# A change to a kernel

A Trainium2 kernel in Tile. Each change is traced through the code before it is run; then its result is given, and at the end why.

## The inputs

From the reference program:

~~~python
D_MODEL = 1024
BATCH = 1
SEQ = 512
DEPTH = 2
A_HEADS = 4
A_KDIM = 128
A_VDIM = 128
A_CHUNK = 64
B_GROUPS = 4
B_GDIM = 128
B_CHUNK = 128
C_QHEADS = 8
C_KVHEADS = 2
C_HDIM = 64
C_WINDOW = 128
C_BLOCK = 128
ROPE_THETA = 500000.0
ROPE_DIM = C_HDIM // 4
N_BRANCH = 3
D_FF = 4 * D_MODEL
EPS = 1e-6
A_KW = A_HEADS * A_KDIM
A_VW = A_HEADS * A_VDIM
B_W = B_GROUPS * B_GDIM
C_QW = C_QHEADS * C_HDIM
C_KVW = C_KVHEADS * C_HDIM
BRANCH_W = A_VW
SPLIT_SIZES = (A_KW, A_VW, A_KW, A_KW, A_VW, B_W, B_W, C_QW, C_KVW, C_KVW, N_BRANCH * D_MODEL)
D_IN = sum(SPLIT_SIZES)
kernel_name = 'hybrid_hgrn2_gmlp_swa_encoder'
_drawn_inputs = setup_inputs
def setup_inputs(seed: int = 0) -> dict:
    key = jax.random.key(seed)
    ks = jax.random.split(key, 14)
    f32 = jnp.float32
    def nrm(k, shape, scale):
        return jax.random.normal(k, shape, f32) * scale
    return {
        'x': nrm(ks[0], (BATCH, SEQ, D_MODEL), 1.0),
        'w_in': nrm(ks[1], (DEPTH, D_MODEL, D_IN), D_MODEL ** -0.5),
        'ln1': 1.0 + nrm(ks[2], (DEPTH, D_MODEL), 0.02),
        'lb_logits': nrm(ks[3], (DEPTH, 2, A_KW), 0.5),
        'a_norm': 1.0 + nrm(ks[4], (DEPTH, A_VDIM), 0.02),
        'w_s': nrm(ks[5], (DEPTH, B_GROUPS, B_CHUNK, B_CHUNK), B_CHUNK ** -0.5),
        'b_s': 1.0 + nrm(ks[6], (DEPTH, B_GROUPS, B_CHUNK), 0.1),
        'sink': nrm(ks[7], (DEPTH, C_QHEADS), 0.5),
        'w_br': nrm(ks[8], (DEPTH, N_BRANCH, BRANCH_W, D_MODEL), BRANCH_W ** -0.5),
        'w_out': nrm(ks[9], (DEPTH, D_MODEL, D_MODEL), D_MODEL ** -0.5),
        'ln2': 1.0 + nrm(ks[10], (DEPTH, D_MODEL), 0.02),
        'w_up': nrm(ks[11], (DEPTH, D_MODEL, D_FF), D_MODEL ** -0.5),
        'w_down': nrm(ks[12], (DEPTH, D_FF, D_MODEL), D_FF ** -0.5),
        'final_norm': 1.0 + nrm(ks[13], (D_MODEL,), 0.02),
    }
def setup_inputs(seed=0):
    import zlib
    import numpy as np
    out = dict(_drawn_inputs(seed))
    spreads = {}
    factors = {}
    for name, (base, spread) in spreads.items():
        noise = np.random.default_rng([zlib.crc32(name.encode()), seed]).standard_normal(out[name].shape)
        drawn = base * np.exp(spread * noise) if base else spread * noise
        out[name] = jnp.asarray(drawn.astype(out[name].dtype))
    for name, factor in factors.items():
        out[name] = (out[name] * factor).astype(out[name].dtype)
    return out
~~~

## The kernel

This version passes the check below. Parts that the changes do not touch are left out, as marked.

~~~python
import contextlib
import math
import numpy as np
import concourse.bass as bass
from concourse import mybir
F32 = mybir.dt.float32
F32R = mybir.dt.float32r
U8 = mybir.dt.uint8
AF = mybir.ActivationFunctionType
ALU = mybir.AluOpType
P = 128
S = 512
D = 1024
KT = D // P
DEPTH = 2
NH = 4
EPS = 1e-6
CW = 1024
GA = 0.044715
GC = 0.7978845608028654
NEG = -3.0e38
LEVELS = [1, 2, 4, 8, 16, 32, 64]
A_Q, A_I, A_FF, A_FB, A_G, B_U, B_V = [i * 512 for i in range(7)]
C_Q, C_K, C_V, G_Z = 3584, 4096, 4224, 4352
def ap_of(t, off, dims):
    return bass.AP(tensor=t.tensor, offset=t.offset + off, ap=[t.ap[0]] + dims)
def pairs(t, off=0):
    return ap_of(t, off, [[1, S // 2], [S // 2, 2]])
def by_two(pt):
    return pt.rearrange("p (a b) -> p a b", b=2)
def natural(t):
    return t.rearrange("p (a b) -> p a b", a=2)
def sorted_(pt):
    return ap_of(pt, 0, [[1, 2], [2, S // 2]])
def _chunk_keys():
    res = []
    for l in range(DEPTH):
        res += [(l, "bu", i) for i in range(4)]
        res += [(l, "f", 0, 0), (l, "f", 0, 1), (l, "q", 0)]
        res += [(l, "un", u, q, i) for u in range(4) for q in range(4) for i in range(2)]
        for h in range(1, NH):
            res += [(l, "f", h, 0), (l, "f", h, 1), (l, "q", h)]
        res += [(l, "ck"), (l, "cv")] + [(l, "cq", j) for j in range(4)]
        res += [(l, "yb", a) for a in range(4)]
        res += [(l, "ag", h) for h in range(NH)]
        res += [(l, "y", br, fl, i) for br in (2, 0) for fl in range(2) for i in range(2)]
        res += [(l, "wo", fl, i) for fl in range(2) for i in range(4)]
        for qd in range(4):
            res += [(l, "up", qd, q, i) for q in range(4) for i in range(2)]
            res += [(l, "dn", qd, q, i) for q in range(4) for i in range(2)]
    return res
CHUNK = {k: i for i, k in enumerate(_chunk_keys())}
SUMMED = [("f", 1, 1), ("q", 1), ("ck",), ("cv",), ("cq", 0), ("cq", 1), ("cq", 2), ("f", 2, 0), ("f", 2, 1), ("q", 2), ("cq", 3)]
TOGETHER = []
def trunk(tc, x0v, xT, xt, ws, fnb, bsb, snk, wst, rope, cmask, amask, ident, out):
    nc = tc.nc
    ctr = [0]
    pools = []
    def pool(**kw):
        p = tc.tile_pool(**kw)
        pools.append(p)
        return p.__enter__()
    cst = pool(name="cst", bufs=1)
    sb = pool(name="sb", bufs=1)
    pad = pool(name="pad", bufs=1)
    ps = pool(name="ps", bufs=4, space=bass.MemoryType.PSUM)
    dram = pool(name="dram", bufs=1, space=bass.MemoryType.DRAM)
    SLOTS = {"x": 16, "l": 8, "l2": 4, "tv": 8, "rb": 1, "jk": 1,
             "xs": 16, "zt": 6,
             "yh": 8,
             "q": 2, "a": 3, "ao": 1, "g": 2, "ch": 7,
             "yi": 16, "th": 4, "mg": 4,
             "h": 26, "u": 4}
    HOME = {t: p for p, ts in {"G": ("xs", "zt"), "Y1": ("yh",), "br": ("q", "a", "ao", "g", "ch"), "Y2": ("yi", "th", "mg"), "mlp": ("h", "u")}.items() for t in ts}
    part = {}
    BANKS = {"m": 2, "a": 2, "c": 2, "s": 2}
    GROUPS = (("m", "m", "c", "c"), ("a", "a", "s", "s"))
    WR, WB, NZ, NCT, NSM = 3, 3, 3, 4, 3
    WQ = {"t3": 4, "b21": 2, "b22": 2}
    def nm(s):
        ctr[0] += 1
        return f"{s}_{ctr[0]}"
    def T(tag, name, dt=F32):
        where = part[HOME[tag]] if tag in HOME else sb
        return where.tile([P, S], dt, tag=tag, bufs=SLOTS[tag], name=nm(name))
    def begin(which):
        part[which] = pool(name=nm(which), bufs=1)
    def end(which):
        del part[which]
        pools.pop().__exit__(None, None, None)
    z4 = [None, 0]
    def Z4(name):
        z4[:] = [sb.tile([P, 4, S], F32, tag="z4", bufs=1, name=nm(name)), 0]
        return z4[0]
    def Z():
        z4[1] += 1
        return z4[0][:, (z4[1] - 1) % 4]
    def Z2(name):
        return part["br"].tile([P, 2, S], F32, tag="z2", bufs=NZ, name=nm(name))
    def SM(tag, w):
        return pad.tile([P, w], F32, tag="sm_" + tag, bufs=4 if tag == "lb" else NSM, name=nm(tag))
    def CT(name):
        return part["br"].tile([P, 3 * P], F32, tag="ct", bufs=NCT, name=nm(name))
    def KD(name):
        return part["br"].tile([P, 3 * P], F32, tag="kd", bufs=2, name=nm(name))
    def PT(tag, name):
        return ps.tile([P, S], F32, tag="p_" + tag, bufs=BANKS[tag], name=nm(name))
    boost = [False]
    def hp():
        return tc.high_priority() if boost[0] else contextlib.nullcontext()
    class later:
        def __init__(self, n):
            self.n = n
        def __enter__(self):
            tc.cur_priority += self.n
        def __exit__(self, *e):
            tc.cur_priority -= self.n
    cnt = [0]
    def const(src, shape, dt=F32, name=None, q=nc.sync):
        t = cst.tile(shape, dt, name=name)
        q.dma_start(t, src)
        return t
    with hp():
        x0v_t = const(x0v, [P, 58 + S], name="x0v_t")
    vec_t = x0v_t[:, 0:58]
    warm = T("jk", "warm", F32R)[:, 0:P]
    nc.vector.memset(warm.bitcast(F32), 0.0)
    wp = PT("s", "warm")
    for _ in range(10):
        nc.tensor.matmul(wp.rearrange("p (a b) -> p a b", a=4), warm, ap_of(warm, 0, [[0, 4], [1, P]]), start=True, stop=True)
    ones_t = cst.tile([P, 1], F32, name="ones_t")
    nc.vector.memset(ones_t, 1.0)
    onep_t = cst.tile([P, 1], F32, name="onep_t")
    nc.vector.memset(onep_t, 1.0)
    mhalf_t = cst.tile([P, 4], F32, name="mhalf_t")
    nc.vector.memset(mhalf_t, -0.5)
    pad_t = pad.tile([P, 120], F32, name="pad_t")
    nc.vector.memset(pad_t, 0.0)
    nc.scalar.activation(pad_t[:, 1:2], pad_t[:, 0:1], AF.Square)
    def ln_ap(which, l, kt):
        c = {"ln1": 0, "ln2": 16, "fn": 32}[which] + (l * 8 if which != "fn" else 0) + kt
        return vec_t[:, c:c + 1]
    def anorm_ap(l):
        return vec_t[:, 40 + l:41 + l]
    ready = {}
    last_w = [None]
    last_u = [None]
    def wload(*key):
        if key in ready:
            return ready.pop(key)
        with hp():
            raw = sb.tile([P, CW], F32, tag="wr", bufs=WR, name=nm("wr"))
            with tc.issue_after(last_u[0].ins) if key[:3] == (0, "f", 1) else contextlib.nullcontext():
                last_w[0] = nc.sync.dma_start(raw, ws[CHUNK[key]])
            return wsplit(raw, CHUNK[key] if key[1:] in SUMMED else None)
    def W(tag):
        return part["wt" if tag == "t3" else "wq"].tile([P, CW], F32, tag=tag, bufs=WQ[tag], name=nm(tag))
    class Unit:
        def __init__(self, *key, behind=None):
            self.key, self.t, self.behind = key, {}, behind
        def chunk(self, q, i):
            return ws[CHUNK[self.key + (q, i)]]
        def load(self, what):
            q = {"b11": 0, "t3": 1, "b22": 2, "b21": 3}[what]
            tag = what if what != "b11" else "t3" if self.key[1] == "un" else "wr"
            ts = self.t[what] = []
            for i in range(2):
                t = W(tag) if tag != "wr" else sb.tile([P, CW], F32, tag="wr", bufs=WR, name=nm("wr"))
                with hp(), tc.issue_after(self.behind[0].ins) if self.behind and what == "t3" else contextlib.nullcontext():
                    d = nc.sync.dma_start(t, self.chunk(q, i))
                    if self.key == (0, "un", 0):
                        last_u[0] = d
                ts.append(t)
            if what == "t3":
                self.add("t3", 2)
        def add(self, what, q):
            with hp():
                for i in range(2):
                    with tc.issue_after(self.behind[0].ins) if self.behind else contextlib.nullcontext():
                        nc.gpsimd.dma_start(self.t[what][i], self.chunk(q, i), accum_op=ALU.add)
    def whl():
        return (sb.tile([P, CW], F32R, tag="wh", bufs=WB, name=nm("wh")),
                sb.tile([P, CW], F32R, tag="wl", bufs=WB, name=nm("wl")))
    cast_i, sub_i, halves_i, third = [None], [None], [None], [None]
    def wsplit(raw, chunk=None):
        hi, lo = whl()
        cast_i[0] = nc.scalar.copy(hi, raw)
        if chunk is not None:
            nc.scalar.activation(lo, hi.bitcast(F32), AF.Copy, scale=-1.0)
            nc.gpsimd.dma_start(lo, ws[chunk].bitcast(F32R), accum_op=ALU.add)
            return hi, lo
        sub_i[0] = nc.vector.tensor_tensor(lo, raw, hi.bitcast(F32), ALU.subtract)
        return hi, lo
    def mm3(pt, whi, wlo, xhi, xlo, first, last):
        o, xh, xl = by_two(pt), pairs(xhi), pairs(xlo)
        nc.tensor.matmul(o, whi, xh, start=first, stop=False)
        nc.tensor.matmul(o, whi, xl, start=False, stop=False)
        return nc.tensor.matmul(o, wlo, xh, start=False, stop=last)
    def proj_part(xs, pt, w, ks):
        hi, lo = w
        for k in ks:
            c = slice(k * P, (k + 1) * P)
            i = mm3(pt, hi[:, c], lo[:, c], xs[k][0], xs[k][1], k == 0, k == KT - 1)
        return i
    def proj(xs, name, *key, bank="m"):
        return proj_w(xs, name, wload(*key), bank=bank, late=key[1:] in SUMMED)
    def proj_w(xs, name, w, koff=0, bank="m", late=False):
        hi, lo = w
        pt = PT(bank, name)
        if late:
            o = by_two(pt)
            for k, x in enumerate(xs):
                for y in x:
                    nc.tensor.matmul(o, hi[:, k * P:(k + 1) * P], pairs(y), start=k == 0 and y is x[0], stop=False)
            for k, x in enumerate(xs):
                nc.tensor.matmul(o, lo[:, k * P:(k + 1) * P], pairs(x[0]), start=False, stop=k == len(xs) - 1)
            return pt
        for k, x in enumerate(xs):
            c = slice((koff + k) * P, (koff + k + 1) * P)
            mm3(pt, hi[:, c], lo[:, c], x[0], x[1], k == 0, k == len(xs) - 1)
        return pt
    def proj_four(xs, name, *key):
        pts = [PT(tag, name) for tag in ("m", "m", "a", "a")]
        for i in range(4):
            hi, lo = wload(*key, i)
            for k2 in range(2):
                k = 2 * i + k2
                for f in range(4):
                    c = slice(k2 * S + f * P, k2 * S + (f + 1) * P)
                    mm3(pts[f], hi[:, c], lo[:, c], xs[k][0], xs[k][1], k == 0, k == KT - 1)
        return pts
    def proj_tok(xs, name, key, group, mid=None):
        pts = [PT(tag, name) for tag in GROUPS[group]]
        nk = len(xs)
        for i in range(nk // 2):
            hi, lo = wload(*key, i)
            for k2 in range(2):
                k = 2 * i + k2
                h, l_ = pairs(hi, k2 * S), pairs(lo, k2 * S)
                turned = mid() if mid and k == nk // 2 - 1 else None
                for t in range(4):
                    tt = slice(t * P, (t + 1) * P)
                    xh, xl = xs[k][0][:, tt], xs[k][1][:, tt]
                    o = by_two(pts[t])
                    with tc.issue_after(turned.ins) if turned else contextlib.nullcontext():
                        nc.tensor.matmul(o, xh, h, start=k == 0, stop=False)
                    nc.tensor.matmul(o, xl, h, start=False, stop=False)
                    nc.tensor.matmul(o, xh, l_, start=False, stop=k == nk - 1)
        return pts
    def split(src, hi, lo, scale=None):
        if scale is None:
            halves_i[0] = nc.scalar.copy(hi, src)
            return nc.vector.tensor_tensor(lo, src, hi.bitcast(F32), ALU.subtract)
        else:
            nc.scalar.activation(hi, src, AF.Copy, scale=scale)
            return nc.vector.scalar_tensor_tensor(lo, src, scale, hi.bitcast(F32), ALU.mult, ALU.subtract)
    def rstd_c(pt, n):
        w = pt.shape[1]
        t = SM("ms", 4)[:, 0:w]
        nc.vector.tensor_scalar(t, pt, 1.0 / n, EPS, ALU.mult, ALU.add)
        r = SM("rs", 4)[:, 0:w]
        nc.gpsimd.tensor_tensor(r, t, mhalf_t[:, 0:w], ALU.pow)
        return r
    def bcast(c):
        pt = PT("s", "bc")
        for j in range(4):
            nc.tensor.matmul(pt[:, j * P:(j + 1) * P], ap_of(c, j, [[0, P]]), id_t, start=True, stop=True)
        return pt
# ... lines 269 to 288 left out
    def norm_tok(which, l, xr, put=None, unit=1.0):
# ... lines 290 to 292 left out
        def add(t, fl):
            j = T("jk", "jk")
            return nc.scalar.activation(j, xr[t][fl], AF.Square, scale=unit, accum_out=n.ss[:, t * 2 + fl:t * 2 + fl + 1])
        def turn(fl, ts, banks="ssss"):
# ... lines 297 to 317 left out
        def end():
            s = SM("s4", 4)
            nc.vector.tensor_tensor(s, ap_of(n.ss, 0, [[2, 4]]), ap_of(n.ss, 1, [[2, 4]]), ALU.add)
            n.rc = rstd_c(s, D)
        n.add, n.turn, n.end = add, turn, end
        return n
    def norm_rows(n):
        pt = bcast(n.rc)
        n.rb = T("rb", "rb")
        nc.scalar.copy(n.rb, pt)
    HT = 2 * P
    def two(pr, i):
        return tuple(x[:, i * HT:(i + 1) * HT] for x in pr)
    def left_sums(new, h, u, v):
        V = nc.vector
        a11, a21, a12, a22 = u[:, 0:HT], u[:, HT:], v[:, 0:HT], v[:, HT:]
        sb_ = part["G"].tile([P, 2, HT], F32, tag="sf", bufs=2, name=nm("sf"))
        V.tensor_tensor(sb_[:, 0], a11, a21, ALU.subtract)
        sa = part["G"].tile([P, 2, HT], F32, tag="sf", bufs=2, name=nm("sf"))
# ... lines 337 to 344 left out
    def left_x(n):
        res = []
        for k in range(4):
            h = {1: two(n.xs[k], 0), 2: two(n.xs[k + 4], 0), 4: two(n.xs[k + 4], 1)}
            left_sums(lambda: T("xs", "xs", F32R), h, n.xf[k], n.xf[k + 4])
            res.append(h)
        return res
    READ = {2: "P12", 7: "P7", 6: "P16", 5: "P165", 3: "P1653", 4: "P74"}
    LOADS = {("up", "dn"): {7: "t3", 2: "b21", 5: "b11", 3: "b22"}, ("dn", "un"): {7: "b11", 2: "b21", 4: "t3", 3: "b22"},
             ("un", "un"): {5: "b11", 2: "b21", 4: "t3", 3: "b22"}}
    LOADS["dn", "up"] = LOADS["up", "dn"]
    def block_products(unit, chain, product, on, nxt=None, order=(1, 7, 6, 2, 5, 4, 3), between=None, inner=None, ahead={}, apart=False, marks=(), apart_sums=False):
# ... lines 357 to 365 left out
        def open_(tag):
            banks[tag] = [PT(tag, "blk" + tag) for _ in range(2)]
        for n in order:
# ... lines 369 to 371 left out
            raw = w[{1: "b11", 2: "b21", 7: "t3", 6: "t3", 5: "b11", 3: "b22", 4: "t3"}[n]]
            pts, hl = banks[tag], []
            tail = apart and n == order[-1]
            if n in ahead:
                with hp():
                    ahead[n]()
            for s_ in range(2):
# ... lines 379 to 387 left out
                if not tail:
                    with tc.issue_after(turned.ins) if turned else contextlib.nullcontext():
                        for p in range(2):
                            mm = product(n, pts[p], p, (2 * s_, 2 * s_ + 1), hl[s_], n in (1, 7))
                turned = between(mm) if between and n == 1 and s_ == 0 else None
            with hp():
# ... lines 394 to 406 left out
            for p in range(2):
                if tail:
                    with tc.issue_after(mm.ins) if p else contextlib.nullcontext():
                        for s_ in range(2):
                            mm = product(n, pts[p], p, (2 * s_, 2 * s_ + 1), hl[s_], False)
                with hp():
                    if n == 1:
                        if p == 0:
                            open_("m")
                        nc.scalar.copy(banks["m"][p], pts[p])
                    else:
                        on(READ[n], p, pts[p])
    def by_token(hs):
        def product(n, pt, p, ks, hl, start):
            t = slice(p * P, (p + 1) * P)
            for k in ks:
                xh, xl = hs[k][n]
                c = (k % 2) * S
                o, h, l_ = by_two(pt), pairs(hl[0], c), pairs(hl[1], c)
                nc.tensor.matmul(o, xh[:, t], h, start=start and k == 0, stop=False, skip_group_check=True)
                nc.tensor.matmul(o, xl[:, t], h, start=False, stop=False, skip_group_check=True)
                i = nc.tensor.matmul(o, xh[:, t], l_, start=False, stop=k == 3, skip_group_check=True)
            return i
        return product
    def down(qd, unit, nxt, hs, ahead, xr, r2, nr2, done, last, marks):
        V = nc.vector
        def on(which, p, pt):
            if which == "P1":
                return
            t, fl, sign = {"P12": (p, 0, 1), "P16": (2 + p, 0, 1), "P7": (2 + p, 1, -1),
                           "P165": (2 + p, 1, -1), "P74": (2 + p, 0, 1), "P1653": (p, 1, -1)}[which]
            r = r2 if sign > 0 else nr2
            V.scalar_tensor_tensor(xr[t][fl], pt, r[:, t:t + 1], xr[t][fl], ALU.mult, ALU.add)
            if qd == 3 and which in ("P12", "P165", "P74", "P1653"):
                done(t, fl)
        block_products(unit, "s", by_token(hs), on, nxt, ahead=ahead, apart=last and qd == 3, marks=marks)
    def up(unit, nxt, xo, between=None, ahead={}):
        V, A = nc.vector, nc.scalar
        u = {}
        hs = [{} for _ in range(4)]
        def product(n, pt, p, ks, hl, start):
            for k in ks:
                xh, xl = (ap_of(x, 0, [[1, P], [P, 2]]) for x in xo[k][n])
                for j in range(2):
                    c = (k % 2) * S + (2 * p + j) * P
                    c = slice(c, c + P)
                    o = by_two(pt[:, j * HT:(j + 1) * HT])
                    nc.tensor.matmul(o, hl[0][:, c], xh, start=start and k + j == 0, stop=False, skip_group_check=True)
                    nc.tensor.matmul(o, hl[0][:, c], xl, start=False, stop=False, skip_group_check=True)
                    i = nc.tensor.matmul(o, hl[1][:, c], xh, start=False, stop=k == 3, skip_group_check=True)
            return i
        def nat(t):
            return t.rearrange("p (j a b) -> p j a b", j=2, a=2)
        def srt(pt):
            return ap_of(pt, 0, [[HT, 2], [1, 2], [2, P]])
        def fresh():
            return T("h", "sh", F32R), T("h", "sl", F32R)
        first = []
        def half(which, p, src):
            hi, lo = first[p] if which == 1 else fresh()
            i = split(src, hi, lo)
            for j in range(2):
                c = slice(j * HT, (j + 1) * HT)
                hs[2 * p + j][which] = hi[:, c], lo[:, c]
            return i
        def square(t):
            A.activation(t, t, AF.Square)
# ... lines 474 to 507 left out
        def late(n):
            for p in range(2):
                if n == 3:
                    V.scalar_tensor_tensor(u[12, p], u[12, p], -1.0, u[11, p], ALU.mult, ALU.subtract)
                half(n, p, u[12, p] if n in (2, 3) else u[22, p])
# ... lines 513 to 515 left out
    def lower_bounds():
        a, b = vec_t[:, 42:50], vec_t[:, 50:58]
        V = nc.vector
# ... lines 519 to 539 left out
        l1p = cst.tile([P, 8], F32, name="l1p")
        V.tensor_tensor(l1p, g, z, ALU.add)
        lbc = cst.tile([P, 8], F32, name="lbc")
        V.tensor_scalar(lbc, lb, 1e-38, None, ALU.max)
        return l1p, lbc
    waiting, at_copy = [], [None]
    def a_gates(l, h, z2, lbs):
        ex = part["br"].tile([P, 4, S], F32, tag="ex", bufs=1, name=nm("ex")) if h % 2 else Z4("ex")
# ... lines 548 to 584 left out
            def logs():
                nc.scalar.activation(ex, ex, AF.Ln)
                nc.vector.tensor_tensor(lf2, lf2, kl2, ALU.subtract)
                for d in range(2):
                    nc.vector.scalar_tensor_tensor(ex[:, 2 * d], ex[:, 2 * d], -1.0, e[d], ALU.mult, ALU.subtract)
# ... lines 590 to 594 left out
    def a_head(l, h, ex, q, vt, oa):
        at = part["br"].tile([P, 4, P], F32, tag="at", bufs=2, name=nm("at"))
        diag = at[:, :, 0:32]
        def attn(k_, q_, w, other):
            pt = PT("a", "at")
            TOGETHER.append(([], True))
            for st in range(4):
                for r in range(0, P, w):
                    k0 = st * P + r
                    q0 = st * P + (r ^ w if other else r)
                    i = nc.tensor.matmul(pt[r:r + w, st * w:(st + 1) * w], k_(k0, w), q_(q0, w), start=True, stop=True, tile_position=(0, r), skip_group_check=True)
                    TOGETHER[-1][0].append(i.ins.name)
            return pt[:, 0:4 * w].rearrange("p (a b) -> p a b", a=4)
        def put(pt, mi):
            nc.vector.copy_predicated(diag, ap_of(amask_t, mi * 32, [[0, 4], [1, 32]]), pt)
        X, R, Y, PP = 0, S, 2 * S, 3 * S
        nc.scalar.activation(ex, ex, AF.Exp)
        qq = part["br"].tile([P, 2, S], F32, tag="qq", bufs=2, name=nm("qq"))
# ... lines 613 to 615 left out
        def plain(t):
            return lambda c0, w: t[:, c0:c0 + w]
        for li, L in enumerate(LEVELS):
            nb = 256 // L
            def turns(t, gap):
                def cols(c0, w):
                    if w <= L:
                        return ap_of(t, c0 + (c0 // L % 2) * gap, [[1, w]])
                    return ap_of(t, c0, [[2 * L, w // (2 * L)], [gap + L, 2], [1, L]])
                return cols
# ... lines 626 to 650 left out
        for dr, (ko, qo) in enumerate(((0, P), (P, 0))):
# ... lines 652 to 659 left out
            st_ = part["br"].tile([P, 3, P], F32, tag="st", bufs=2, name=nm("st"))
# ... lines 661 to 691 left out
        on = T("l", "on")
        nc.scalar.activation(on, pt, AF.Copy, scale=anorm_ap(l))
        oa.append(on)
        yield
    def steps(run, n):
        for _ in range(n):
            with hp():
                next(run)
    def overlap(run, tail, side, between):
        for i in range(len(LEVELS)):
            steps(run, 1)
            if i < 4:
                steps(tail, 1)
            if i:
                next(side, None)
            if i in between:
                between[i]()
# ... lines 709 to 712 left out
    def x_load(k):
        t = T("l", "x")
        with hp():
            nc.sync.dma_start(t, xT[:, k])
        x0.append(t)
# ... lines 718 to 721 left out
    raw, hi, lo = sb.tile([P, CW], F32, tag="wr", bufs=WR, name=nm("wr")), *whl()
# ... lines 723 to 751 left out
    xspill = dram.tile([P, 4, D], F32, name="xspill")
    thd = dram.tile([P, 12, D], F32, name="thd")
    mbd = dram.tile([P, 4, D], F32, name="mbd")
    mcd = dram.tile([P, 4, S], F32, name="mcd")
    for l in range(DEPTH):
        xs = n1.xs
        def evac(pt, tag, name):
            t = T(tag, name)
            with hp():
                nc.vector.tensor_tensor(natural(t), sorted_(pt), natural(n1.rb), ALU.mult)
            return t
        def a_ffb(h):
            z2 = Z2("z2") if h else None
            parts = [z2[:, d] if h else T("zt", "z2") for d in range(2)]
            for d in range(2):
                pt = proj(xs, f'f{h}', l, 'f', h, d)
                with hp():
                    nc.vector.tensor_tensor(natural(parts[d]), sorted_(pt), natural(n1.rb), ALU.mult)
            return a_gates(l, h, z2 if h else parts, lbs)
        def gates_0():
            return a_ffb(0), evac(proj(xs, "q", l, "q", 0), "l", "q")
        def project_0():
            pts = [proj(xs, "f0", l, "f", 0, d, bank="c") for d in range(2)]
            norm_rows(n1)
            z2 = [evac(pt, "zt", "z2") for pt in pts]
            return z2, proj(xs, "q", l, "q", 0, bank="s")
        def evac_0(z2, pt):
            return z2, evac(pt, "l", "q")
        def gelu2(z, after=None):
            sq = T("jk", "gs")
            nc.scalar.activation(sq, z, AF.Square, scale=math.sqrt(GA))
            nc.vector.scalar_tensor_tensor(sq, sq, 1.0, z, ALU.add, ALU.mult)
            with tc.issue_after(after.ins) if after else contextlib.nullcontext():
                nc.scalar.activation(sq, sq, AF.Tanh, scale=GC)
            nc.vector.scalar_tensor_tensor(z, sq, 1.0, z, ALU.add, ALU.mult)
            return z
        def project_bu():
            if l:
                norm_rows(n1)
            pts = proj_four(xs, "bu", l, "bu")
            if l == 0:
                head_0.extend(project_0())
            return [evac(pt, "l2", "bu") for pt in pts]
        bu, head_0 = [], []
        if l == 0:
# ... lines 797 to 812 left out
        def on_tok(which, p, pt):
            A, V = nc.scalar, nc.vector
# ... lines 815 to 831 left out
        def on_gate(i):
            w = {}
            def keep(z, t, fl):
                nc.scalar.dma_start(thd[:, i * 4 + t, fl * S:(fl + 1) * S], z)
            def on(which, p, pt):
                A, V = nc.scalar, nc.vector
# ... lines 838 to 852 left out
        def first_u():
            bu.extend(project_bu())
            if early == 0:
                head_0.extend(gates_0())
# ... lines 857 to 868 left out
        if l == 0:
            amask_t = cst.tile([P, 5 * 32], U8, name="amask_t")
# ... lines 871 to 875 left out
        cmask_t = part["br"].tile([P, 3 * P], F32, tag="cmask", bufs=1, name=nm("cmask"))
# ... lines 877 to 879 left out
        nc.gpsimd.dma_start(bsb_t, bass.AP(tensor=bsb.tensor, offset=bsb.offset + l * 512, ap=[[0, P], [1, 512]]))
        nc.gpsimd.dma_start(cos_t, rope[:, 0])
        nc.gpsimd.dma_start(sin_t, rope[:, 1])
        oa = []
        run = a_head(l, 0, *head_0, vt, oa)
        steps(run, len(LEVELS))
        for i in range(4):
            gelu2(bu[i])
        for t in range(4):
            v = gelu2(bv[t], third[0] if l and t == 3 else None)
            st = SM("bn", 6)
            nc.vector.bn_stats(st, v)
            mv = SM("mv", 2)
            nc.vector.bn_aggr(mv, st)
            rs = SM("lr", 1)
            nc.vector.tensor_scalar(rs, mv[:, 1:2], 4 * EPS, None, ALU.add)
            nc.gpsimd.tensor_tensor(rs, rs, mhalf_t[:, 0:1], ALU.pow)
            nc.vector.tensor_scalar(v, v, mv[:, 0:1], rs[:, 0:1], ALU.subtract, ALU.mult)
        yb = []
        for g in range(4):
            pt = PT("c", "mx")
            for n in range(4):
                nc.tensor.matmul(pt[:, n * P:(n + 1) * P], bv[n][:, g * P:(g + 1) * P], wst_t[:, g * P:(g + 1) * P], start=True, stop=True)
            y = T("g", "yb")
            bb = ap_of(bsb_t, g * P, [[0, 4], [1, P]])
            nc.vector.tensor_tensor(y.rearrange("p (a b) -> p a b", a=4), pt.rearrange("p (a b) -> p a b", a=4), bb, ALU.add)
            nc.vector.scalar_tensor_tensor(bu[g], y, 0.5, bu[g], ALU.mult, ALU.mult)
            yb.append(bu[g])
        def y_split(ys, tag):
            res = []
            for y in ys:
                hi, lo = T(tag, "yh", F32R), T(tag, "yl", F32R)
                split(y, hi, lo)
                res.append((hi, lo))
            return res
        ys = y_split(yb, "yh")
        def merge_b(a):
            hi, lo = wload(l, "yb", a)
            for p in range(2):
                th = T("l2", "thB")
                parts = mbd[:, 2 * p:2 * p + 2, a * HT:(a + 1) * HT]
                nc.gpsimd.dma_start(th.rearrange("p (a b) -> p a b", a=2), thd[:, 2 * p:2 * p + 2, a * HT:(a + 1) * HT])
                pt = PT("m", "yB")
                for j in range(2):
                    t, o = slice((2 * p + j) * P, (2 * p + j + 1) * P), by_two(pt[:, j * HT:(j + 1) * HT])
                    for k, (xh, xl) in enumerate(ys):
                        h, l_ = (ap_of(w, k * HT, [[1, P], [P, 2]]) for w in (hi, lo))
                        nc.tensor.matmul(o, xh[:, t], h, start=k == 0, stop=False)
                        nc.tensor.matmul(o, xl[:, t], h, start=False, stop=False)
                        nc.tensor.matmul(o, xh[:, t], l_, start=False, stop=k == 3)
                with hp():
                    nc.vector.scalar_tensor_tensor(th, th, 1.0, pt, ALU.add, ALU.mult)
                nc.gpsimd.dma_start(parts, th.rearrange("p (a b) -> p a b", a=2))
        sg = []
        def gate_a():
            sg.append(evac(proj(xs, "ag", l, "ag", len(sg)), "l2", "ag"))
        def silu(z, after):
            th = T("jk", "th")
            with tc.issue_after(after.ins):
                nc.scalar.activation(th, z, AF.Tanh, scale=0.5)
            nc.vector.scalar_tensor_tensor(z, th, 1.0, z, ALU.add, ALU.mult)
        for t, view in ((cos_t, natural), (sin_t, sorted_)):
            nc.vector.tensor_tensor(view(t), view(t), natural(n1.rb), ALU.mult)
        def rot(pt, name):
            sh, z = T("g", "sh"), T("ch", name)
            with hp():
                nc.vector.stream_shuffle(sh, pt, list(range(8, 16)) + list(range(8)) + list(range(16, 32)))
                nc.vector.tensor_tensor(natural(z), sorted_(pt), natural(cos_t), ALU.mult)
            nc.vector.tensor_tensor(sh, sh, sin_t, ALU.mult)
            nc.vector.tensor_tensor(natural(z), natural(z), sorted_(sh), ALU.add)
            return z
        def project(h):
            return a_ffb(h), evac(proj(xs, "q", l, "q", h), "q", "q")
        def head(h, gq, between={}):
            nonlocal run
            nxt = a_head(l, h, *gq, vt, oa)
            overlap(nxt, run, banded, between)
            run = nxt
        head_1 = project(1)
        lo64, hi64 = slice(0, 64), slice(64, 128)
        ckp = proj(xs, "ck", l, "ck")
        ck = rot(ckp, "ck")
        cvT = evac(proj(xs, "cv", l, "cv"), "ch", "cv")
        k2 = [T("tv", "k2", F32R), T("tv", "k2", F32R)]
        klz = [T("tv", "kl", F32R), T("tv", "kl", F32R)]
        for g, r in enumerate((lo64, hi64)):
            nc.scalar.copy(k2[g][lo64], ck[r])
            nc.scalar.copy(k2[g][hi64], ck[r])
            nc.gpsimd.memset(klz[g][hi64 if g == 0 else lo64].bitcast(F32), 0.0)
            nc.vector.tensor_tensor(klz[g][r], ck[r], k2[g][r].bitcast(F32), ALU.subtract)
        cv = T("ch", "cvt")
        def turn_v():
            pt = PT("c", "vT")
            for n in range(4):
                nc.tensor.transpose(pt[:, n * P:(n + 1) * P], cvT[:, n * P:(n + 1) * P], id_t)
            nc.scalar.copy(cv, pt)
        def c_q(j):
            z = rot(proj(xs, "cq", l, "cq", j), "cq")
            qs = [T("ch", "q2", F32R), T("ch", "q2", F32R)]
            for h, (r, o) in enumerate(((lo64, hi64), (hi64, lo64))):
                with tc.issue_after(at_copy[0].ins) if j == 0 else contextlib.nullcontext():
                    nc.scalar.copy(qs[h][r], z[r])
                nc.vector.tensor_tensor(qs[h][o], z[r], qs[h][r].bitcast(F32), ALU.subtract)
            return qs
        yc = []
        def c_scores(j, n, qs):
            lo_, hi_ = max(n - 1, 0), min(n + 2, 4)
            nk = (hi_ - lo_) * P
            mo = (lo_ - (n - 1)) * P
            mx, sums, es = SM("mx", 2), SM("su", 2), SM("es", 2)
            Ps = []
            for h in range(2):
                hd = j * 2 + h
                t = slice(n * P, (n + 1) * P)
                pt = PT("c", "sc")
                o = by_two(pt[:, :nk])
                for i, kk in enumerate((k2[h], klz[h])):
                    nc.tensor.matmul(o, qs[h][:, t], ap_of(kk, lo_ * P, [[1, nk // 2], [nk // 2, 2]]), start=i == 0, stop=i == 1)
                s = CT("sc")
                nc.vector.tensor_tensor_reduce(natural(s[:, :nk]), ap_of(pt, 0, [[1, 2], [2, nk // 2]]), natural(cmask_t[:, mo:mo + nk]), -0.125, snk_t[:, l * 8 + hd:l * 8 + hd + 1], ALU.add, ALU.min, mx[:, h:h + 1])
                Ps.append(s)
            for h in range(2):
                nc.scalar.activation(Ps[h][:, :nk], Ps[h][:, :nk], AF.Exp, scale=-1.0, bias=mx[:, h:h + 1], accum_out=sums[:, h:h + 1])
            nc.vector.tensor_tensor(es, mx, snk_t[:, l * 8 + 2 * j:l * 8 + 2 * j + 2], ALU.subtract)
            nc.scalar.activation(es, es, AF.Exp)
            nc.vector.tensor_tensor(es, es, sums, ALU.add)
            nc.vector.reciprocal(es, es)
            for h in range(2):
                if h == 0:
                    nc.vector.tensor_scalar(Ps[h][:, :nk], Ps[h][:, :nk], es[:, h:h + 1], None, ALU.mult)
                else:
                    nc.scalar.activation(Ps[h][:, :nk], Ps[h][:, :nk], AF.Copy, scale=es[:, h:h + 1])
            return j, n, lo_, hi_ - lo_, Ps
        def c_out(j, n, lo_, nb, Ps):
            if n == 0:
                yc.append(T("l", "yc"))
            pT = part["br"].tile([P, 3, 2, P], F32, tag="pT", bufs=1, name=nm("pT"))
            for h in range(2):
                pt = PT("s", "pT")
                for b in range(nb):
                    c = slice(b * P, (b + 1) * P)
                    nc.tensor.transpose(pt[:, c], Ps[h][:, c], id_t)
                nc.scalar.copy(pT[:, :nb, h], pt[:, :nb * P].rearrange("p (a b) -> p a b", a=nb))
            po = PT("s", "po")
            TOGETHER.append(([], False))
            for b in range(nb):
                kb = (lo_ + b) * P
                for h, r in enumerate((lo64, hi64)):
                    i = nc.tensor.matmul(po[r, 0:P], cv[:, kb + h * 64:kb + (h + 1) * 64], pT[:, b, h], start=b == 0, stop=b == nb - 1, tile_position=(0, h * 64), skip_group_check=True)
                    TOGETHER[-1][0].append(i.ins.name)
            nc.scalar.copy(yc[j][:, n * P:(n + 1) * P], po[:, 0:P])
        def gates(tag, i, fl):
            res = []
            for t in range(4):
                z = T(tag, "th")
                nc.gpsimd.dma_start(z, thd[:, i * 4 + t, fl * S:(fl + 1) * S])
                res.append(z)
            return res
        def fill(*ds):
            with later(30000):
                for d in ds:
                    gate_a() if d is None else merge_b(d)
        def c_run():
            prev, qs = None, c_q(0)
            for j in range(4):
                for n in range(4):
                    cur = c_scores(j, n, qs)
                    if (j, n) == (0, 0):
                        turn_v()
                    if n == 1 and j < 3:
                        nxt = c_q(j + 1)
                    if prev is not None:
                        c_out(*prev)
                    prev = cur
                    yield
                qs = nxt
            c_out(*prev)
        banded = c_run()
        head(1, head_1, {2: lambda: fill(0), 5: lambda: fill(1)})
        head(2, project(2))
        fill(2, 3)
        head(3, project(3))
        steps(run, 3)
        for _ in banded:
            pass
        fill(None, None, None, None)
        with later(30000):
            ys = y_split(yc, "yh")
            for z in sg:
                silu(z, halves_i[0])
            kept = []
            for fl in range(2):
                th = gates("ch", 1, fl)
                pts = proj_tok(ys, "yC", (l, "y", 2, fl), 0)
                for t in range(4):
                    if fl == 0:
                        kept.append(T("l", "mC"))
                    m = th[t] if fl else kept[t]
                    with hp():
                        i = nc.vector.scalar_tensor_tensor(m, th[t], 1.0, pts[t], ALU.add, ALU.mult)
                    if fl == 0:
                        first_c = i
                    if fl:
                        nc.gpsimd.dma_start(mcd[:, t], m)
                    else:
                        nc.gpsimd.dma_start(m, mbd[:, t, 0:S], accum_op=ALU.add)
                if fl == 0:
                    with later(-30000), hp(), tc.issue_after(first_c.ins):
                        next(run)
        ys = []
        for h in range(4):
            hi, lo = T("tv", "yh", F32R), T("tv", "yl", F32R)
            with tc.issue_after(first_c.ins):
                nc.vector.scalar_tensor_tensor(oa[h], oa[h], 0.5, sg[h], ALU.mult, ALU.mult)
                split(oa[h], hi, lo)
            ys.append((hi, lo))
        end("br")
        begin("Y2")
        mcs = []
        def turn_sum(fl):
            for d in range(4 * fl, 4 * fl + 4):
                pt = PT("s" if fl else "c", "mT")
                for t in range(4):
                    tp = nc.tensor.transpose(pt[:, t * P:(t + 1) * P], mcs[fl][t][:, (d % 4) * P:(d % 4 + 1) * P], id_t)
                if d % 4 == 1:
                    pair = tp
                hi, lo = T("yi", "mgh", F32R), T("yi", "mgl", F32R)
                with hp():
                    summed[0] = split(pt, hi, lo)
                ms[d] = (hi, lo)
            return pair
        ms, summed, last_m = [None] * KT, [None], [None]
        for fl in range(2):
            th = gates("th" if fl else "l2", 2, fl)
            mc = kept if fl == 0 else [T("mg", "mC") for _ in range(4)]
            if fl:
                for t in range(4):
                    nc.gpsimd.dma_start(mc[t], mcd[:, t])
                    last_m[0] = nc.gpsimd.dma_start(mc[t], mbd[:, t, S:], accum_op=ALU.add)
            pts = proj_tok(ys, "yA", (l, "y", 0, fl), fl)
            for t in range(4):
                with hp():
                    with tc.issue_after(summed[0].ins) if fl and t > 1 else contextlib.nullcontext():
                        nc.vector.scalar_tensor_tensor(th[t], th[t], 1.0, pts[t], ALU.add, ALU.mult)
                    nc.vector.tensor_tensor(mc[t], mc[t], th[t], ALU.add)
            mcs.append(mc)
            if fl == 0:
                turn_sum(0)
        xr = [[T("l", "xr"), T("l", "xr")] for _ in range(4)]
        def residual():
            for fl in range(2):
                for t in range(4):
                    with tc.issue_after(last_w[0].ins):
                        nc.gpsimd.dma_start(xr[t][fl], xsrc[:, t, fl * S:(fl + 1) * S])
        xf, xo, xb, xa = [None] * KT, [{} for _ in range(4)], [None] * 4, [None] * 4
        Z4("xf")
        def put_x(d, src, g):
            V = nc.vector
            t = xf[d] = Z() if d < 4 else T("h", "xf")
            nc.scalar.activation(t, src, AF.Copy, scale=g)
            if d < 4:
                p1 = T("l2", "x1", F32R).rearrange("p (a b) -> p a b", a=2)
                split(t[:, 0:HT], p1[:, 0], p1[:, 1])
                xo[d][1] = p1[:, 0], p1[:, 1]
                b_ = xb[d] = T("tv", "xb", F32R), T("tv", "xb", F32R)
                sd = T("rb", "sd")[:, 0:HT]
                V.tensor_tensor(sd, t[:, 0:HT], t[:, HT:], ALU.subtract)
                xo[d][7] = two(b_, 0)
                split(sd, *xo[d][7])
            else:
                d -= 4
                sa = xa[d] = T("h", "sa")
                V.tensor_tensor(sa[:, 0:HT], t[:, HT:], xf[d][:, HT:], ALU.subtract)
                V.scalar_tensor_tensor(sa[:, HT:], sa[:, 0:HT], -1.0, xf[d][:, 0:HT], ALU.mult, ALU.subtract)
                a_ = T("x", "xh", F32R), T("x", "xl", F32R)
                split(sa, *a_)
                xo[d][5], xo[d][6] = two(a_, 0), two(a_, 1)
        def rest_of_x():
            for d in range(4):
                v_ = T("x", "xh", F32R), T("x", "xl", F32R)
                split(xf[d + 4], *v_)
                xo[d][2], xo[d][4] = two(v_, 0), two(v_, 1)
        def last_of_x():
            with tc.issue_after(sub_i[0].ins):
                for d in range(4):
                    sd = T("h", "sd")[:, 0:HT]
                    nc.vector.scalar_tensor_tensor(sd, xf[d + 4][:, 0:HT], -1.0, xa[d][:, HT:], ALU.mult, ALU.subtract)
                    xo[d][3] = two(xb[d], 1)
                    split(sd, *xo[d][3])
        n2 = norm_tok("ln2", l, xr, put_x)
        for fl in range(2):
            pts = proj_tok(ms, "wo", (l, "wo", fl), fl, None if fl else lambda: (residual(), turn_sum(1))[1])
            for t in range(4):
                with hp():
                    nc.vector.scalar_tensor_tensor(xr[t][fl], pts[t], 0.5, xr[t][fl], ALU.mult, ALU.add)
                    n2.add(t, fl)
            if fl == 0:
                with hp():
                    n2.turn(0, range(4), "cccc")
        end("Y2")
        end("Y1")
        begin("wt")
        begin("wq")
        begin("mlp")
        unit = Unit(l, "up", 0, behind=last_m)
        for what in ("b11", "t3", "b21", "b22"):
            unit.load(what)
        def rest_of_norm(mm):
            with hp():
                with tc.issue_after(mm.ins):
                    tp = n2.turn(1, range(4), "ssaa")
                n2.end()
            return tp
        last = l + 1 == DEPTH
        Z4("u")
        n1 = norm_tok("ln1", l + 1, xr, None, 1.0 / math.sqrt(D) if last else 1.0)
        fn_t, held = [], []
        def finish(ts):
            n = len(ts)
            ss = SM("s4", 4)[:, 0:n]
            nc.vector.scalar_tensor_tensor(ss, ap_of(n1.ss, 2 * ts[0], [[2, n]]), EPS, ap_of(n1.ss, 2 * ts[0] + 1, [[2, n]]), ALU.add, ALU.add)
            rc = SM("rs", 4)[:, 0:n]
            nc.gpsimd.tensor_tensor(rc, ss, mhalf_t[:, 0:n], ALU.pow)
            return lambda: scaled(ts, rc)
        def scaled(ts, rc):
            for i, t in enumerate(ts):
                nc.scalar.activation(xr[t][0], xr[t][0], AF.Copy, scale=rc[:, i:i + 1])
                nc.vector.scalar_tensor_tensor(xr[t][1], xr[t][1], rc[:, i:i + 1], fn_t[1], ALU.mult, ALU.mult)
                for fl in range(2):
                    q = nc.scalar if (t, fl) == (1, 0) else nc.sync
                    q.dma_start(out[:, t, fl * S:(fl + 1) * S], xr[t][fl])
        def done(t, fl):
            sq = n1.add(t, fl)
            if not last:
                nc.gpsimd.dma_start(xspill[:, t, fl * S:(fl + 1) * S], xr[t][fl])
            if last:
                if fl == 0:
                    nc.vector.tensor_tensor(xr[t][0], xr[t][0], fn_t[0], ALU.mult)
                if (t, fl) == (0, 1):
                    held.append(finish((0,)))
                elif (t, fl) == (1, 1):
                    with tc.issue_after(sq.ins):
                        held.pop()()
                    finish((1,))()
                elif (t, fl) == (3, 0):
                    finish((2, 3))()
            elif t % 2:
                n1.turn(fl, (t - 1, t), "ssss" if (t, fl) == (1, 1) else "mmmm")
        r2, nr2 = SM("r2", 4), SM("r2", 4)
        def factors(mm):
            tp = rest_of_norm(mm)
            nc.vector.tensor_tensor(r2, n2.rc, n2.rc, ALU.mult)
            nc.vector.tensor_scalar(nr2, r2, -1.0, None, ALU.mult)
            return tp
        for qd in range(4):
            nxt = Unit(l, "dn", qd)
            hs, ahead, marks = up(unit, nxt, xo) if qd else up(unit, nxt, xo, factors, {4: rest_of_x, 5: last_of_x})
            if l == 0 and qd == 1:
                with tc.issue_after(marks[0][0].ins):
                    lbs = lower_bounds()
            unit, nxt = nxt, Unit(l, "up", qd + 1) if qd < 3 else None if last else Unit(l + 1, "un", 0)
            if qd == 3:
                if last:
                    for fl in range(2):
                        fn_t.append(Z())
                        nc.sync.dma_start(fn_t[fl], bass.AP(tensor=fnb.tensor, offset=fnb.offset + fl * S, ap=[[0, P], [1, S]]))
            if qd == 3:
                late = [ahead[n] for n in (6, 2, 5)]
                ahead = {6: lambda: [f() for f in late]}
            down(qd, unit, nxt, hs, ahead, xr, r2, nr2, done, last, marks)
            unit = nxt
        if not last:
            with hp():
                n1.end()
            end("mlp")
            begin("G")
        xsrc = xspill
    for p in reversed(pools):
        p.__exit__(None, None, None)
def _chunks(w_in, w_br, w_out, w_up, w_down):
    def tproj(w, cols):
        return w[:, cols].reshape(KT, P, P).transpose(1, 0, 2).reshape(P, CW)
    def halves(w, r, cols):
        return rows(w, r, cols.reshape(S // 2, 2).T.reshape(S))
    def rows(w, r, cols):
        return w[r:r + 2 * P, cols].reshape(2, P, S).transpose(1, 0, 2).reshape(P, CW)
    def col(base, i):
        return np.arange(base + i * P, base + (i + 1) * P)
    qcols = [np.concatenate([np.arange(C_Q + j * 64, C_Q + j * 64 + 64), np.arange(C_Q + (4 + j) * 64, C_Q + (4 + j) * 64 + 64)]) for j in range(4)]
    crows = np.concatenate([q - C_Q for q in qcols])
# ... lines 1270 to 1345 left out
_NAMES = ["x0v", "xT", "xt", "ws", "fnb", "bsb", "snk", "wst", "rope", "cmask", "amask", "ident"]
def _together(order):
    at = {n: float(k) for k, n in enumerate(order)}
    for names, first in TOGETHER:
        k = (min if first else max)(at[n] for n in names)
        for j, n in enumerate(names):
            at[n] = k + (j + 1) / 64 if first else k - (len(names) - j) / 64
    return sorted(order, key=at.get)
def kernel(**inputs):
# ... lines 1355 to 1359 left out
    def build(order):
        nc = _bacc.Bacc("TRN2", target_bir_lowering=False, num_devices=1, dynamic_dma_scratch_size=4096)
        args = [nc.dram_tensor(n, v.shape, mybir.dt.from_np(v.dtype), kind="ExternalInput").ap() for n, v in arrays.items()]
        args.append(nc.dram_tensor("out_0_dram", (P, 4, D), F32, kind="ExternalOutput").ap())
        TOGETHER.clear()
        with _tile.TileContext(nc, schedule_with_timeline_sim=True) as tc:
            trunk(tc, *args)
            if order:
                pe = {i.name: i for i in tc.nc.cur_bb.bb.instructions if i.engine == mybir.EngineType.PE}
                for a, b in zip(order, order[1:]):
                    tc.add_manual_dep(pe[b], a, mybir.DependencyInfo(mybir.DependencyClass.NoSync, mybir.DependencyReason.DATA), reason="order")
        return nc
    def products_of(nc):
        return [i.name for f in nc.m.functions for b in f.blocks for i in b.instructions if isinstance(i, mybir.InstMatmult)]
# ... lines 1374 to 1378 left out
~~~

## The check

Each version is built for the chip and then run in the instruction-level simulator with its race detector on. The run must end, and the outputs must be finite and agree with the reference within bounds. A version can fail by a data race, a semaphore race, a deadlock, NaN or inf, wrong values, a read of memory that it has not written, or a refusal by the build. The simulator fills memory that was never written with NaN and refuses most reads of bytes that still belong to an earlier tile. Tile gives a tile its slot at its first write; tiles of one tag take their slots in the order in which the code first writes them, while other ready work may be reordered; a deadlock over slots is found when the kernel is built.

## Change 1, to the kernel above

~~~diff
--- before.py
+++ after.py
@@ -1057,20 +1057,20 @@
         banded = c_run()
         head(1, head_1, {2: lambda: fill(0), 5: lambda: fill(1)})
         head(2, project(2))
-        fill(2, 3)
+        fill(2)
         head(3, project(3))
         steps(run, 3)
         for _ in banded:
             pass
         fill(None, None, None, None)
         with later(30000):
-            ys = y_split(yc, "yh")
+            ycs = y_split(yc, "yh")
             for z in sg:
                 silu(z, halves_i[0])
             kept = []
             for fl in range(2):
                 th = gates("ch", 1, fl)
-                pts = proj_tok(ys, "yC", (l, "y", 2, fl), 0)
+                pts = proj_tok(ycs, "yC", (l, "y", 2, fl), 0)
                 for t in range(4):
                     if fl == 0:
                         kept.append(T("l", "mC"))
@@ -1086,6 +1086,7 @@
                 if fl == 0:
                     with later(-30000), hp(), tc.issue_after(first_c.ins):
                         next(run)
+            merge_b(3)
         ys = []
         for h in range(4):
             hi, lo = T("tv", "yh", F32R), T("tv", "yl", F32R)
~~~

### Trace

1. The diff in order.
 - `fill(2, 3)` becomes `fill(2)`. The early `merge_b(3)` goes, with its `wr`/`wh`/`wl` triple, two `l2` tiles `th`, two `m` banks, and its write of `mbd` columns 768 to 1023.
 - `ys = y_split(yc, "yh")` becomes `ycs = ...`: eight tiles of tag `yh`, under a new name.
 - `proj_tok(ys, "yC", ...)` becomes `proj_tok(ycs, ...)`.
 - `merge_b(3)` is added after the `fl` loop, inside `later(30000)`.

2. Which `ys` does the late call read? `merge_b` looks the name up when called: `for k, (xh, xl) in enumerate(ys)`. In the old text `ys` had become the yc halves by that line. With the rename it is still `y_split(yb, "yh")`, because `ys = []` comes after the call. The right values are named, so no fault of naming arises.

3. Does the DRAM order of `mbd` hold? Call a=3 writes `mbd[:, 2p:2p+2, 768:1024]`. The fl=0 accumulate reads `mbd[:, t, 0:S]`, columns 0 to 511, written by a=0 and a=1. The read of `mbd[:, t, S:]` comes in the yA loop, traced after the late call. The writer precedes the reader in the code, so this closes.

4. Do the yb halves still exist at that time? `"yh": 8`. `y_split` over four entries makes 4 hi and 4 lo, which is 8 tiles, so the yb split fills all 8 slots. `ycs` makes another 8 of the same tag through `T(tag, "yh", F32R)`. Tile releases a tile after all its accessors, and the accessors now include the matmuls of `merge_b(3)`. Those run k = 0..3 and read both `xh` and `xl`, so every one of the 8 old tiles is held. The first write of `ycs[0]`'s hi, `nc.scalar.copy(hi, src)` in `split`, must therefore follow `merge_b(3)`'s matmuls. Formerly the last reader was the earlier `fill(2, 3)`, which needed nothing from the yc split.

5. Can `merge_b(3)` run before `ycs` exists? Its weights come from `wload(l, "yb", 3)`: one `wr`, one `wh`, one `wl`, with `WR, WB = 3, 3`. Tiles of a tag are first written in code order. From the yC projection on, the order in `wh` is:
 - (y,2,0,0)
 - (y,2,0,1)
 - (y,2,1,0)
 - (y,2,1,1)
 - (yb,3)

 None of these keys is in `SUMMED`, and `ready` would have to hold (l,"yb",3) to skip the load; no printed line puts it there. The first three can fill the three slots. The fourth needs a slot released by an earlier one, and the fifth needs two releases. A release of (y,2,0,0) needs its matmuls in `proj_tok(ycs, ...)`, `nc.tensor.matmul(o, xh, h, start=k == 0, ...)`, which read `xs[k][0]` and `xs[k][1]` for k = 0, 1: `ycs[0]` and `ycs[1]`.

6. The chain, written out: `ycs[0]` hi written → needs the old `yh` slot → needs the `merge_b(3)` matmuls → needs `wh` for (yb,3) → needs `wh` of (y,2,0,0) and (y,2,0,1) released → needs the yC matmuls → needs `ycs[0]` written. It is a cycle on every schedule. `later(30000)` only shifts priority and frees no slot.

7. Does another resource agree? `merge_b(3)` takes `PT("m", "yB")`, with two `m` banks. Group 0 uses `("m", "m", "c", "c")` for both fl trips, so four `m` tiles come before it and must be evacuated after the yC matmuls. That closes a second loop of the same form through PSUM.

8. The `l2` tag has 4 slots. `fill(None ×4)` puts the four `sg` tiles there, read last in `nc.vector.scalar_tensor_tensor(oa[h], oa[h], 0.5, sg[h], ...)`, behind `first_c`. The late `th` tiles wait for two of those reads, and `first_c` itself waits on the yC matmuls. The `sg` reads do not themselves need `th`, so this is delay on its own, yet it hangs from the cycle in step 6.

9. Operands and space: every instruction is of a kind the code already issues with these shapes, and no tag has more slots. No read of stale bytes is reached, since the old tiles are not released early; the refusal to release them is what stalls.

10. Forecast: the slot cycle over `yh` against `wh` (and `m`) arises in layer 0, independently of timing, and a slot deadlock is found while the kernel is built. No other fault is met earlier.

Verdict before the run: it deadlocks (chance of passing: 3 in 100).

### Result

The version deadlocked.

~~~text
DeadlockException: Deadlock detected!
Tile yh_801_4276 (needed by I-4278, InstTensorCopy from kernel.py::252) is waiting for a slot of tag 'yh' of pool 'Y1_314' (bufs=8); all of that tag's slots are held by yh_366_1966, yh_368_1970, yh_370_1974, yh_372_1978, yl_367_1967, yl_369_1971, yl_371_1975, yl_373_1979.
Tile th_837_4403 (needed by I-4404, InstDMACopy from kernel.py::1035) is waiting for a slot of tag 'ch' of pool 'br_315' (bufs=7); all of that tag's slots are held by th_813_4304, th_814_4306, th_815_4308, th_816_4310, th_834_4397, th_835_4399, th_836_4401.
Tile thB_851_4483 (needed by I-4484, InstDMACopy from kernel.py::921) is waiting for a slot of tag 'l2' of pool 'sb' (bufs=4); all of that tag's slots are held by ag_785_4175, ag_790_4208, ag_795_4241, ag_800_4274.
Tile wh_846_4441 (needed by I-4443, InstTensorCopy from kernel.py::187) is waiting for a slot of tag 'wh' of pool 'sb' (bufs=3); all of that tag's slots are held by wh_822_4318, wh_825_4348, wh_843_4411.
Tile wr_875_4607 (needed by I-4608, InstDMACopy from kernel.py::154) is waiting for a slot of tag 'wr' of pool 'sb' (bufs=3); all of that tag's slots are held by wr_845_4439, wr_848_4477, wr_872_4577.
If the tiles on a line above must be live at the same time, raise bufs= for their tag or give some of them another tag.
  line 1375, in kernel: nc = build(_together(products_of(build(None))))
  line 1366, in build: with _tile.TileContext(nc, schedule_with_timeline_sim=True) as tc:
~~~

## Trying a fix

Steps 4 and 6 found it. `yh_801_4276`, a yc half, waits for one of the 8 `yh` slots; `yh_366_1966` to `yl_373_1979` are the yb halves that the late `merge_b(3)` holds. The `ch`, `l2`, `wh` and `wr` lines hang from that wait.

~~~diff
--- before.py
+++ after.py
@@ -1065,5 +1065,5 @@
         fill(None, None, None, None)
         with later(30000):
-            ycs = y_split(yc, "yh")
+            ycs = y_split(yc, "x")
             for z in sg:
                 silu(z, halves_i[0])
~~~

The yc halves take 8 of the 16 `x` slots, which likely hold `xs`, last read by the `ag` projections traced before them. `yh` keeps the yb halves, so yC can run and free `wh` and `m`. The late `thB` then waits only for `sg` reads behind `first_c`. No bytes are added, and `put_x` comes later. The risk is a left-out holder of `x`, or the long `l2` chain meeting the forced matmul order of the second build. Chance of passing: 85 in 100.

The patched version passed the check.

The run confirms that the yc halves, moved to `x`, let `merge_b(3)` stay behind both yC trips; the patched version was not run on a chip. The patch cures the fault and keeps the whole change. The yc halves now wait for earlier `x` tiles. That these are `xs` was a guess at left-out lines, marked "likely"; passing shows no deadlock there, not who held the slots.

## Why change 1 failed

The deciding rule is that tiles of one tag take slots in code order, and that a slot stays held until its tile's last accessor. The check's description gives the order of the first writes, and the holders that the message lists fit the second part. Before the change, every `merge_b` call stood ahead of the yc split in the code. The last reader of the yb halves therefore needed nothing made from the yc halves, and one tag could serve both sets in turn.

On a chip. The build stops while the instructions are being ordered, so no program exists and nothing reaches a chip.

The trace in hindsight. Steps 4 to 6 decided it, and the recount agrees with them. Step 7's four `m` tiles over two `fl` trips also recount, but the message does not list that tag, and the patched version keeps those banks in the same order and passes. The loop through PSUM was thus not a fault of its own: it closed only through the yc halves' wait for `yh`. The same holds for the `wh` order, which the patched version also leaves alone. Step 8 called the `l2` wait a delay hanging from the cycle; the patched version still has that wait and passes, which fits. Step 5 noted that no printed line fills `ready` with (l,"yb",3), and the message's `wr` tile numbered just before the waiting `thB` fits a normal load of that chunk.

To carry over. When a consumer is moved past the point where a full tag is filled again, list which tiles it still reads and what it must first acquire; if a slot that it needs is freed only by work on the new tiles, and the new tiles need the slots that it holds, the two wait on each other.
